# A change to a kernel

A Trainium2 kernel in raw Bass. Each change is traced through the code before it is run; then its result is given, and at the end why.

## The inputs

From the reference program:

~~~python
D_MODEL = 2048
BATCH = 1
SEQ = 256
DEPTH = 1
GRID_W = 64
WIN_R = 8
WIN_C = 16
ATTN_HEADS = 8
HEAD_DIM = 128
D_ATTN = ATTN_HEADS * HEAD_DIM
D_CONV = D_MODEL // 2
CONV_WIDTH = 31
CONV_PAD = CONV_WIDTH // 2
D_FF = -(-8 * D_MODEL // (3 * 256)) * 256
EPS = 1e-6
IN_SPLITS = [D_ATTN, D_ATTN, D_ATTN, D_CONV, D_CONV, D_MODEL, D_MODEL]
N_IN = sum(IN_SPLITS)
DEPTH_2 = 2
SB_HEADS = 8
SB_HEAD_DIM = 128
SB_WIDTH = SB_HEADS * SB_HEAD_DIM
POOL_WINDOWS = (2, 4, 8, 16)
POOL_GROUPS = len(POOL_WINDOWS)
POOL_WIDTH = D_MODEL - SB_WIDTH
POOL_GROUP_DIM = POOL_WIDTH // POOL_GROUPS
MIX_WIDTH = SB_WIDTH + POOL_WIDTH
EVEN_IN = 4 * SB_WIDTH + 2 * POOL_WIDTH
BLOCK_Q = 128
RWKV_HEAD_DIM = 64
RWKV_HEADS = D_MODEL // RWKV_HEAD_DIM
DECAY_LORA = 96
ICLR_LORA = 96
GN_EPS = 64e-5
L2_EPS = 1e-12
LN_EPS = 1e-5
DEEPNORM_ALPHA = (2 * DEPTH_2) ** 0.25
DEEPNORM_BETA = (8 * DEPTH_2) ** -0.25
N_EVEN = (DEPTH_2 + 1) // 2
N_ODD = DEPTH_2 // 2
_drawn_inputs = setup_inputs
def setup_inputs(seed=0):
    out = dict(first_inputs(seed))
    for name, value in second_inputs(seed + 1).items():
        if name != "x":
            out[name + "_2"] = value
    return out
def setup_inputs(seed=0):
    import zlib
    import numpy as np
    out = dict(_drawn_inputs(seed))
    spreads = {}
    factors = {'conv_ln_b': 3.09,
     'od_w1_2': 8.0,
     'od_w2_2': 8.0,
     'od_a0_2': 7.508,
     'od_k_k_2': 30.801,
     'od_k_a_2': 5.575,
     'od_gn_w_2': 6.726,
     'od_gn_b_2': 25.154}
    for name, (base, spread) in spreads.items():
        noise = np.random.default_rng([zlib.crc32(name.encode()), seed]).standard_normal(out[name].shape)
        drawn = base * np.exp(spread * noise) if base else spread * noise
        out[name] = __import__('jax').numpy.asarray(drawn.astype(out[name].dtype))
    for name, factor in factors.items():
        out[name] = (out[name] * factor).astype(out[name].dtype)
    return out
~~~

## The kernel

This version passes the check below. Parts that the changes do not touch are left out, as marked.

~~~python
from contextlib import ExitStack
import numpy as np
import concourse.bass as bass
from concourse import mybir
F32 = mybir.dt.float32
F32R = mybir.dt.float32r
ALU = mybir.AluOpType
ACT = mybir.ActivationFunctionType
AX = mybir.AxisListType
P = 128
NT = 256
DM = 2048
DT = 16
# ... lines 14 to 55 left out
UNITS, SLABS, U0, N0, U1 = [], [], {}, {}, {}
for _n, _ss in ORDER:
    U0[_n], N0[_n] = len(UNITS), len(SLABS)
# ... lines 59 to 81 left out
    for n, (name, _) in enumerate(SLABS):
# ... lines 83 to 92 left out
for _m, _ in UNITS:
# ... lines 94 to 99 left out
    for u, (n, _) in enumerate(UNITS):
# ... lines 101 to 108 left out
LANDING = _landings()
# ... lines 110 to 130 left out
def rep(ap, n):
    return ap.unsqueeze(1).to_broadcast([ap.shape[0], n, ap.shape[1]])
def fl(b):
    return b.rearrange("p a b -> p (a b)")
TAKES = {"job": 6, "norm": 3}
def _chains():
    todo = []
    for c in range(5):
        for h in range(2):
            if c < 4:
                todo += [("job", c, 2 * h), ("job", c, 2 * h + 1)]
            if c:
                todo.append(("norm", c - 1, h))
    items, turns, left, ended, norms = [[], [], []], [], [0, 0, 0], set(), set()
    alive, held = [0, 1, 2], [None, None, None]
    while alive:
        for k in range(3):
# ... lines 148 to 158 left out
            need = [("job", c, 2 * g), ("job", c, 2 * g + 1)] if kind == "norm" else [("job", c - 1, g)] if c else []
# ... lines 160 to 164 left out
            if kind == "norm":
                norms.add(len(turns))
            turns.append(k)
            left[k] -= 1
            if not left[k]:
                ended.add(held[k])
# ... lines 171 to 174 left out
def _counts_of_chains():
    base, state, outs, bonus, normed = [], {}, {}, {}, {}
    for k in range(3):
        at, rows = [0, 0, 0, 0], []
        for kind, c, g in CHAIN[k]:
            rows.append(tuple(at))
# ... lines 181 to 188 left out
        rows.append(tuple(at))
        base.append(rows)
    return base, state, outs, bonus, normed
# ... lines 192 to 200 stand in the diff
            ("lora1", k + 1, 18, 1), ("kk", k + 19, 6, 1), ("kk", k + 26, 3, 1), ("kk", k + 33, 3, 1),
            ("lora2", k + 11, 8, 1), ("lora2", k + 19, 8, 1), ("mix1", k + 3, 8, 1),
            ("decay", k + 27, 16, 1),
# ... lines 204 to 207 left out
    at = [[] for _ in range(NU)]
    for task, first, units, n in rows:
# ... lines 210 to 214 left out
EARLY = (U0["w_gate_up"], U0["ev_w_in"])
# ... lines 216 to 223 left out
SEMS = """vec xc0 xc1 xc2 xc3 cst bias raw0 raw1 raw2 raw3 raw4 hi lo unit lh ev eva val dr0 dr1 dr2 dr3 th tl
sq sq_add st rt rs filled z ga aw cv at_vt at_vc at_pe at_act at_dve cn_pe cn_act cn_dve c_h c_l mg mh ml
# ... lines 226 to 230 left out
def build_block(nc, d, out):
    ctx = ExitStack()
    with ctx:
# ... lines 234 to 258 left out
        def C(name):
            o, w = CST[name]
            return cst[:, o:o + w]
# ... lines 262 to 272 left out
        SB = [ctx.enter_context(nc.psum_tensor(f"SB{i}", [P, 512], F32))[:] for i in range(4)]
# ... lines 274 to 279 left out
        bias = blk("bias", 8, 0, [P, 8, 6, 64])
# ... lines 281 to 287 left out
        ga = blk("ga", 7, 0, [P, DT, NT])
        gb = blk("gb", 8, 0, [P, DT, NT])
        sg = blk("sg", 8, 12288, [P, 4, NT])
# ... lines 291 to 342 left out
        be, ka = BKW[:, :, 0, :], BKW[:, :, 1, :]
# ... lines 344 to 393 left out
        def sync_program(e):
# ... lines 395 to 398 left out
            for i, (n, ku) in enumerate(UNITS):
                name, sl = SLABS[n]
                if W0 <= i < WS:
                    e.wait_ge(s["unit"], PRIOR[i] + 1)
                    to, done = dw[(i - W0) % 8], s[f"dr{(i - W0) // 2 % 4}"]
                else:
                    m = NTH[i]
                    k, _, prior = LANDING[m]
# ... lines 407 to 424 left out
        def scalar_program(e):
            def split(u):
                for i in range(SPLIT[u - 1] if u else 0, SPLIT[u]):
# ... lines 428 to 430 left out
                    k, uses, _ = LANDING[m]
                    e.wait_ge(s[f"raw{k}"], 32 * uses)
                    if PRIOR[i] >= 0:
                        e.wait_ge(s["unit"], PRIOR[i] + 1)
# ... lines 435 to 454 left out
            def stream(name, empty=None, tiles=None, turn=None, late=None):
                for u in range(U0[name], U1[name]):
# ... lines 457 to 468 left out
                    if u in ENDS:
                        n = ENDS[u]
                        empty(n, SLABS[n][1], n - N0[name])
# ... lines 472 to 474 left out
                    if late and u in ENDS:
                        late(ENDS[u], ENDS[u] - N0[name])
                    side(u)
            def emptied(n):
                key, count = EMPTIED[n]
                e.wait_ge(s[key], count)
            def low(n, o):
                e.wait_ge(s["unit"], END[n] + 1)
                e.copy(o, two(n, 1)).then_inc(s["lh"], 1)
            def scale1():
                yield
                for q in range(4):
# ... lines 487 to 496 stand in the diff
                        e.wait_ge(s["vec"], 16)
                    if i % 4 == 0:
                        e.wait_ge(s[f"xc{i // 4}"], 16)
                    e.activation(uH[:, i, :], x[:, i, :], ACT.Copy, scale=V("g_pre", i)).then_inc(s["th"], 1)
            def empty_in(n, sl, j):
                if sl < 8:
                    low(n, qk[:, 2 * sl:2 * sl + 2, :])
# ... lines 504 to 518 stand in the diff
                    else:
                        o = gq(sl - 28)
                        e.wait_ge(s["z"], 4)
# ... lines 522 to 524 left out
                    e.wait_ge(s["val"], j + 1)
                    e.activation(o, o, ACT.Sigmoid).then_inc(s["ga"], 1)
            def attention(hh):
# ... lines 528 to 530 left out
                for h in range(4 * hh, 4 * hh + 4):
# ... lines 532 to 534 left out
                    for tk in range(2):
                        e.activation(s_[:, tk, :], s_[:, tk, :], ACT.Exp, bias=mx[:, tk:tk + 1], scale=1.0,
# ... lines 537 to 547 left out
            def conv_norm():
# ... lines 549 to 557 left out
                e.activation(rsB, SB[1][:, 0:256], ACT.Sqrt, bias=C("eps")[:, 0:1], scale=1.0 / 1024).then_inc(s["cn_act"], 1)
                yield
                e.wait_ge(s["cn_dve"], 3)
                for j in range(8):
                    e.activation(csq[:, j, :], acc[:, j, :], ACT.Silu, bias=V("cln_b", j), scale=V("cln_g", j)).then_inc(s["cn_act"], 1)
# ... lines 563 to 570 left out
            def empty_conv(n, sl, j):
# ... lines 572 to 578 left out
                e.copy(mH[:, 2 * j:2 * j + 2, :], ga[:, 2 * j:2 * j + 2, :]).then_inc(s["mh"], 1)
            def empty_post(fb, sqb, total, key):
                def empty(n, sl, j):
# ... lines 582 to 585 left out
                    emptied(n)
# ... lines 587 to 591 left out
            def inverse_root(o, i, eps, scale, done, count):
                e.activation(o, i, ACT.Ln, bias=C("eps")[:, eps:eps + 1], scale=scale).then_inc(s[done], 1)
# ... lines 594 to 598 left out
            def u2_tile(i):
                if i < DT:
                    if i == 0:
                        e.wait_ge(s["unit"], U1["w_out"])
                    e.wait_ge(s["h1"], i + 1)
                    e.activation(u2H[:, i, :], x[:, i, :], ACT.Copy, scale=V("g_fpre", i)).then_inc(s["th"], 1)
            def scale2():
                yield
                yield
                for q in range(4):
                    e.wait_ge(s["h1"], 4 * q + 4)
                    e.activation(sq2[:, 4 * q:4 * q + 4, :], x[:, 4 * q:4 * q + 4, :], ACT.Square).then_inc(s["sq"], 1)
                    yield
# ... lines 612 to 621 stand in the diff
                e.activation(sgf[:, b, :], sgf[:, b, :], ACT.Silu).then_inc(s["silu"], 1)
            def high_gu(g):
                b = slice(2 * (g % 2), 2 * (g % 2) + 2)
                e.wait_ge(s["hm"], g + 1)
                e.copy(hH[:, 2 * g:2 * g + 2, :], hf[:, b, :]).then_inc(s["hh"], 1)
            def empty_gu(n, sl, j):
                g, b = j // 2, slice(2 * (j // 2 % 2), 2 * (j // 2 % 2) + 2)
                if sl < 22:
# ... lines 630 to 639 stand in the diff
                        e.wait_ge(s["hl"], g - 1)
                    low(n, hf[:, b, :])
                    if g:
                        high_gu(g)
            def x_tile(i):
                if i < DT:
                    if i == 0:
                        e.wait_ge(s["unit"], U1["w_down"])
                    e.wait_ge(s["h2"], i + 1)
                    e.copy(xH[:, i, :], x[:, i, :]).then_inc(s["th"], 1)
            def empty_ev(n, sl, j):
                if j == 0:
                    e.wait_ge(s["h2"], DT)
                if sl < 8:
                    low(n, qk2[:, 2 * sl:2 * sl + 2, :])
# ... lines 655 to 661 stand in the diff
                    low(n, o[:, i:i + 2, :])
                    emptied(n)
                    e.activation(o[:, i:i + 2, :], o[:, i:i + 2, :], ACT.Silu).then_inc(s["silu"], 1)
            def sticks(hh):
# ... lines 666 to 668 left out
                for h in range(4 * hh, 4 * hh + 4):
# ... lines 670 to 676 left out
                    e.activation(l_, a_, ACT.Ln, bias=C("ones")[:, 0:1], scale=1.0).then_inc(s["sk_act"], 1)
# ... lines 678 to 726 left out
            def norm_pair(key, which, i, y, outx, done):
                e.wait_ge(s[key + "_u"], NORMED_BY["times", i // 2])
                for k in (i, i + 1):
                    e.activation(outx[:, k, :], y[:, k, :], ACT.Identity, bias=V("ln_b", 16 * which + k),
# ... lines 731 to 737 left out
            def mix(m, which, to, free):
                if free:
                    e.wait_ge(s["unit"], free)
# ... lines 741 to 751 left out
            def halves():
                for r in range(9):
                    if r < 8:
                        e.wait_ge(s["unit"], W1 - 8 + 2 * (r // 2) + 2)
# ... lines 756 to 774 left out
            def lora2():
                for j, bname in enumerate(("w0", "a0")):
                    for i in range(0, DT, 2):
# ... lines 778 to 780 left out
                        for k in range(2):
                            b_ = b[:, 256 * k:256 * k + 256]
                            if j == 0:
                                o_ = rh[:, i + k, :]
                            else:
                                o_, b_ = be[:, 4 * (i + k):4 * (i + k) + 4, :], b_.rearrange("p (c t) -> p c t", c=4)
                            e.activation(o_, b_, ACT.Sigmoid, bias=V(bname, i + k)).then_inc(s["lo_w"], 1)
# ... lines 788 to 829 left out
            def empty_k(n, sl, j):
                e.wait_ge(s["unit"], END[n] + 1)
# ... lines 832 to 835 left out
            def empty_v(n, sl, j):
# ... lines 837 to 845 left out
                e.wait_ge(s["unit"], END[n] + 1)
# ... lines 847 to 858 left out
            def job(k, n, c, g):
                t_ = sets[k]
                p0, a0, _, _ = BASE[k][n]
# ... lines 862 to 879 left out
            def norm(k, n, c, h):
                p0, a0, d0, _ = BASE[k][n]
                o_, q = rh[:, 8 * h:8 * h + 8, 64 * c:64 * c + 64], fl(sets[k]["M34"].rearrange("p j h t -> p (j h) t"))
                e.wait_ge(s[f"jd{k}"], d0 + 1)
                e.activation(q.rearrange("p (j t) -> p j t", j=8), o_, ACT.Square).then_inc(s[f"ja{k}"], 1)
# ... lines 885 to 887 left out
                e.activation(q, banks[k][1], ACT.Ln, bias=C("eps")[:, 2:3], scale=1.0 / 64).then_inc(s[f"ja{k}"], 1)
# ... lines 889 to 904 left out
            tasks = {"scale1": scale1(), "attention0": attention(0), "attention1": attention(1),
                     "conv_norm": conv_norm(), "scale2": scale2(), "sticks0": sticks(0), "sticks1": sticks(1),
# ... lines 907 to 913 left out
            stream("w_in", empty_in, lambda u: [u_tile(i) for i in tile_range(u, 4)])
# ... lines 915 to 917 left out
            split(U0["w_gate_up"])
            post_rt("p1")
            u2_tile(0)
            stream("w_gate_up", empty_gu, around_split("w_gate_up", u2_tile, 1))
# ... lines 922 to 938 left out
        def vector_program(e):
            def tt(o, a, b, op):
                return e.tensor_tensor(o, a, b, op)
# ... lines 942 to 966 left out
            def stream(name, empty, tiles=None, turn=None, behind=None):
                for u in range(U0[name], U1[name]):
# ... lines 969 to 978 left out
                    if u in ENDS:
                        n = ENDS[u]
                        empty(n, SLABS[n][1], n - N0[name])
# ... lines 982 to 984 left out
                    if behind and u - 1 in ENDS and ENDS[u - 1] >= N0[name]:
                        behind(ENDS[u - 1] - N0[name])
                    side(u)
            def emptied(n):
                key, count = EMPTIED[n]
                e.wait_ge(s[key], count)
            def high(n, o):
# ... lines 992 to 998 stand in the diff
                    if q > 1:
                        e.wait_ge(s["sq_add"], 4 * norm + q - 1)
                    tt(x_[:, 0:4, :], x_[:, 0:4, :], x_[:, 4 * q:4 * q + 4, :], ALU.add).then_inc(s["sq_add"], 1)
                    if q < 3:
# ... lines 1003 to 1015 stand in the diff
                    if i == 1:
                        e.wait_ge(s["vec"], 16)
                    if i % 4 == 1:
                        e.wait_ge(s[f"xc{i // 4}"], 16)
# ... lines 1020 to 1032 stand in the diff
                elif sl < 12:
                    o_ = vF[:, 2 * sl - 16:2 * sl - 14, :]
                elif sl < 16:
                    o_ = z[:, 2 * sl - 24:2 * sl - 22, 15:271]
                elif sl < 20:
                    o_ = sg[:, 2 * (sl % 2):2 * (sl % 2) + 2, :]
                elif sl < 28:
                    o_ = ga[:, 2 * sl - 40:2 * sl - 38, :]
# ... lines 1041 to 1056 stand in the diff
                    e.wait_ge(s["z"], j // 2 + 1)
                    ts(acc[:, j, :], z[:, j, 0:256], vec[:, o_ + j * 31:o_ + j * 31 + 1], V("b_dw", j),
                       ALU.mult, ALU.add).then_inc(s["cv"], 1)
                    for tap in range(1, 31):
                        e.wait_ge(s["cv"], 31 * j + tap)
                        stt(acc[:, j, :], z[:, j, tap:tap + 256], vec[:, o_ + j * 31 + tap:o_ + j * 31 + tap + 1],
                            acc[:, j, :], ALU.mult, ALU.add).then_inc(s["cv"], 1)
# ... lines 1064 to 1066 left out
                tt(csq[:, 0:4, :], acc[:, 0:4, :], acc[:, 4:8, :], ALU.add).then_inc(s["cv"], 1)
                e.wait_ge(s["cv"], 249)
                tt(csq[:, 0:2, :], csq[:, 0:2, :], csq[:, 2:4, :], ALU.add).then_inc(s["cv"], 1)
                yield
            def attention(hh):
# ... lines 1072 to 1075 left out
                yield
                for h in range(4 * hh, 4 * hh + 4):
                    b, s_, mx = SB[h % 2], sc[h % 2], S8[:, 2 * (h % 2):2 * (h % 2) + 2]
# ... lines 1079 to 1085 stand in the diff
                    e.wait_ge(s["at_dve"], 8 * h + 2)
                    e.tensor_reduce(mx, s_, AX.X, ALU.max).then_inc(s["at_dve"], 1)
                    e.wait_ge(s["at_dve"], 8 * h + 3)
# ... lines 1089 to 1102 left out
            def conv_norm():
                e.wait_ge(s["cn_act"], 1)
                tt(acc, acc, rep(rsA, 8), ALU.subtract).then_inc(s["cn_dve"], 1)
# ... lines 1106 to 1108 left out
                tt(csq[:, 0:4, :], csq[:, 0:4, :], csq[:, 4:8, :], ALU.add).then_inc(s["cv"], 1)
                e.wait_ge(s["cv"], 251)
                tt(csq[:, 0:2, :], csq[:, 0:2, :], csq[:, 2:4, :], ALU.add).then_inc(s["cv"], 1)
# ... lines 1112 to 1116 left out
                tt(acc, acc, rep(rsB, 8), ALU.mult).then_inc(s["cn_dve"], 1)
# ... lines 1118 to 1123 left out
            def empty_ao(n, sl, j):
                q = slice(2 * j, 2 * j + 2)
                high(n, sc[j % 2])
                emptied(n)
                e.wait_ge(s["ga"], 4 + j + 1)
                tt(ga[:, q, :], ga[:, q, :], sc[j % 2], ALU.mult).then_inc(s["aw"], 1)
            def empty_conv(n, sl, j):
                q = slice(2 * j, 2 * j + 2)
                high(n, sc[j % 2])
                emptied(n)
                e.wait_ge(s["ga"], 13 + j)
                tt(gq(j), gq(j), sc[j % 2], ALU.mult).then_inc(s["aw"], 1)
                e.wait_ge(s["aw"], 8 + j + 1)
                tt(ga[:, q, :], ga[:, q, :], gq(j), ALU.add).then_inc(s["mg"], 1)
                split(END[n])
                e.wait_ge(s["mh"], j + 1)
                tt(mL[:, q, :], ga[:, q, :], mH[:, q, :].bitcast(F32), ALU.subtract).then_inc(s["ml"], 1)
# ... lines 1141 to 1144 left out
            def squares(sqb, total, key):
                def behind(j):
                    if 0 < j < 7:
# ... lines 1148 to 1150 left out
                        tt(total, total, sqb[:, 2 * (j % 2):2 * (j % 2) + 2, :], ALU.add).then_inc(s["sq_sum"], 1)
# ... lines 1152 to 1154 left out
            def post_tile(i, fb, gname, key, done):
                stt(fb[:, i, :], fb[:, i, :], V(gname, i), rsA, ALU.mult, ALU.mult).then_inc(s["p_f"], 1)
                e.wait_ge(s["p_f"], 16 * POST[key] + i + 1)
                tt(x[:, i, :], x[:, i, :], fb[:, i, :], ALU.add).then_inc(s[done], 1)
            def u2_tile(i):
                if i < DT:
                    post_tile(i, f1, "g_post", "p1", "h1")
                if i:
                    e.wait_ge(s["th"], 16 + i)
                    stt(u2L[:, i - 1, :], x[:, i - 1, :], V("g_fpre", i - 1), u2H[:, i - 1, :].bitcast(F32),
# ... lines 1165 to 1175 stand in the diff
                o = (hf if j % 2 else sgf)[:, b, :]
                emptied(N0["w_gate_up"] + j)
                tt(o, o, rep(rsU, 2), ALU.mult).then_inc(s["val"], 1)
                if j % 2:
                    q = slice(2 * g, 2 * g + 2)
                    e.wait_ge(s["val"], 36 + j + 1)
                    e.wait_ge(s["silu"], g + 1)
                    tt(o, sgf[:, b, :], o, ALU.mult).then_inc(s["hm"], 1)
                    e.wait_ge(s["hh"], g + 1)
                    tt(hL[:, q, :], o, hH[:, q, :].bitcast(F32), ALU.subtract).then_inc(s["hl"], 1)
# ... lines 1186 to 1202 left out
            def sticks(hh):
# ... lines 1204 to 1208 left out
                for h in range(4 * hh, 4 * hh + 4):
# ... lines 1210 to 1215 left out
                    tt(l_, l_, st2, ALU.add).then_inc(s["sk_dve"], 1)
                    e.wait_ge(s["sk_dve"], 9 * h + 2)
                    for c in (0, 256):
                        tt(l_[:, c:c + P], l_[:, c:c + P], C("causal"), ALU.mult).then_inc(s["sk_dve"], 1)
# ... lines 1220 to 1227 left out
                    for c in (0, 256):
                        tt(a_[:, c:c + P], a_[:, c:c + P], C("ncausal"), ALU.add).then_inc(s["sk_dve"], 1)
# ... lines 1230 to 1237 left out
            def pool_windows():
# ... lines 1239 to 1242 left out
                for g in range(4):
                    us = pu[:, 2 * g:2 * g + 2, :]
                    emptied(N0["ev_w_in"] + 16 + g)
                    src = us
                    for j in range(g + 1):
                        k = 1 << j
                        e.wait_ge(s["pw"], n)
                        tt(pw[j % 2][:, :, 16:272], src[:, :, 16:272], src[:, :, 16 - k:272 - k], ALU.add).then_inc(s["pw"], 1)
# ... lines 1251 to 1254 left out
                    tt(pf, src[:, :, 16:32], rep(cnt[:, g, :], 2), ALU.mult).then_inc(s["pw"], 1)
# ... lines 1256 to 1279 left out
            def empty_ln(key, y, outx, part, total):
                def empty(n, sl, j):
                    q = slice(2 * j, 2 * j + 2)
                    if j < 6:
# ... lines 1284 to 1287 left out
                        stt(y[:, q, :], outx[:, q, :], ALPHA, y[:, q, :], ALU.mult, ALU.add).then_inc(s[key + "_s"], 1)
                        if j:
# ... lines 1290 to 1292 left out
                            tt(total, total if j > 1 else y[:, 0:2, :], y[:, q, :], ALU.add).then_inc(s["y_sum"], 1)
                    else:
                        e.wait_ge(s[key + "_y"], 1)
                        e.wait_ge(s["lh"], HALVED[n])
                        tt(y[:, q, :], y[:, q, :], two(n, 0), ALU.add).then_inc(s["ev"], 1)
                        emptied(n)
                        tt(y[:, q, :], y[:, q, :], part, ALU.add).then_inc(s[key + "_s"], 1)
                return empty
            def centre(key, y, outx, sqb):
# ... lines 1302 to 1304 left out
                stt(y[:, 12:16, :], outx[:, 12:16, :], ALPHA, rep(rsA, 4), ALU.mult, ALU.subtract).then_inc(s[key + "_y"], 1)
                yield
                e.wait_ge(s[key + "_s"], 6)
                for q in range(3):
                    qs = slice(4 * q, 4 * q + 4)
                    tt(y[:, qs, :], y[:, qs, :], rep(rsA, 4), ALU.subtract).then_inc(s[key + "_y"], 1)
                    yield
                for q in (1, 2):
# ... lines 1313 to 1315 left out
                    tt(sqb[:, 0:4, :], sqb[:, 0:4, :], sqb[:, 4 * q:4 * q + 4, :], ALU.add).then_inc(s["y_sum"], 1)
                e.wait_ge(s["y_sum"], SUMMED[key] + 7)
                tt(sqb[:, 0:2, :], sqb[:, 0:2, :], sqb[:, 2:4, :], ALU.add).then_inc(s["y_sum"], 1)
                yield
                yield
            def less_mean(key, n, y):
                g = LESS_MEAN[n]
                q = slice(g.start, g.stop)
                tt(y[:, q, :], y[:, q, :], rep(rsU, len(g)), ALU.subtract).then_inc(s[key + "_u"], 1)
# ... lines 1325 to 1333 left out
            def norm_steps(key, y):
                for what, n in NORM_STEPS[2:]:
                    if what == "less":
                        less_mean(key, n, y)
                    else:
                        q = slice(2 * n, 2 * n + 2)
                        e.wait_ge(s[key + "_u"], NORMED_BY["less", (n + 1) // 2])
                        tt(y[:, q, :], y[:, q, :], rep(rsB, 2), ALU.mult).then_inc(s[key + "_u"], 1)
                        yield n
            def rest(m, which, p, to):
                for i in (2 * p, 2 * p + 1):
                    e.wait_ge(s["part"], 16 * m + i + 1)
                    stt(to[:, i, 1:256], x[:, i, 0:255], V("mu", 16 * which + i), to[:, i, 1:256],
                        ALU.mult, ALU.add).then_inc(s["mixd"], 1)
# ... lines 1348 to 1351 left out
            def parts_v():
                for q in range(4):
                    qs = slice(4 * q, 4 * q + 4)
                    e.wait_ge(s["unit"], WS - 4 + q + 1)
# ... lines 1356 to 1365 left out
            def zero():
                e.wait_ge(s["unit"], W1 - 4)
# ... lines 1368 to 1370 left out
                e.wait_ge(s["unit"], W1 - 2)
                e.memset(sets[1]["M2"], 0.0).then_inc(s["zero"], 1)
                yield
            def lora1():
                for t in range(18):
                    if t < 16:
                        for n in (2 * t, 2 * t + 1):
                            i, which, dst = n % 16, 1 if n < 16 else 4, lm[n % 4]
                            e.wait_ge(s["lo_part"], n + 1)
                            stt(dst[:, 1:256], x[:, i, 0:255], V("mu", 16 * which + i), dst[:, 1:256],
                                ALU.mult, ALU.add).then_inc(s["lo_rest"], 1)
# ... lines 1382 to 1393 left out
            def decay():
                def un(b):
                    return fl(b).rearrange("p (c t) -> p c t", t=64)
                for q in range(4):
# ... lines 1398 to 1402 left out
                    for i in range(4 * q, 4 * q + 4):
                        e.tensor_tensor_scan(rh[:, i, :], C("reset"), rh[:, i, :], 0.0, ALU.mult, ALU.add).then_inc(s["dec_d"], 1)
                    for i in range(4):
                        ts(tm[:, i, :].rearrange("p (c t) -> p c t", c=4),
                           be[:, 16 * q + 4 * i:16 * q + 4 * i + 4, :], -1.0, V("k_a", 4 * q + i),
                           ALU.add, ALU.mult).then_inc(s["dec_d"], 1)
                    yield
                    e.wait_ge(s["dec_d"], 14 * q + 8)
                    stt(ka[:, qu, :], un(tm), 1.0, ka[:, qu, :], ALU.add, ALU.mult).then_inc(s["dec_d"], 1)
# ... lines 1412 to 1423 left out
            def solve():
                for i in range(8):
                    e.wait_ge(s["sv_pe"], i + 1)
                    tt(X[:, 8 * i:8 * i + 8, :], SB[1 + 2 * (i % 2)].rearrange("p (u s) -> p u s", u=8),
                       rep(C("nlow"), 8), ALU.mult).then_inc(s["sv_dve"], 1)
# ... lines 1429 to 1438 left out
                for r in range(1, 32):
                    for bb in range(2):
# ... lines 1441 to 1446 left out
                        e.tensor_reduce(Xs[:, bb, 0:r, r:r + 1], m, AX.X, ALU.add).then_inc(s["sv_sol"], 1)
# ... lines 1448 to 1466 left out
            def empty_r(n, sl, j):
                e.wait_ge(s["dec_d"], 14 * (j // 2) + 13)
                e.wait_ge(s["unit"], END[n] + 1)
# ... lines 1470 to 1476 left out
            def job(k, n, c, g):
                t_ = sets[k]
                p0, _, d0, _ = BASE[k][n]
# ... lines 1480 to 1482 left out
                for h, b in enumerate((b0, b1)):
                    tt(t_["M34"][:, :, h, :], by_job(b[:, 0:256]), rep(C("incl"), 4), ALU.mult).then_inc(s[f"jd{k}"], 1)
                    tt(t_["M2"][up, :, h, :], by_job(b[up, 256:512]), rep(C("strict")[up], 4), ALU.mult).then_inc(s[f"jd{k}"], 1)
# ... lines 1486 to 1492 left out
                if c < 3:
# ... lines 1494 to 1496 left out
                    if c:
                        tt(q, q, pt, ALU.add).then_inc(s[f"jd{k}"], 1)
# ... lines 1499 to 1503 left out
            def norm(k, n, c, h):
                p0, a0, d0, _ = BASE[k][n]
                es, cs = slice(8 * h, 8 * h + 8), slice(64 * c, 64 * c + 64)
                o_, q = rh[:, es, cs], fl(sets[k]["M34"].rearrange("p j h t -> p (j h) t"))
                e.wait_ge(s[f"jp{k}"], p0 + 1)
                stt(o_, banks[k][0].rearrange("p (j t) -> p j t", j=8), -1.0 / 64, o_, ALU.mult, ALU.add).then_inc(s[f"jd{k}"], 1)
# ... lines 1510 to 1512 left out
                tt(o_, o_, q.rearrange("p (j t) -> p j t", j=8), ALU.mult).then_inc(s[f"jd{k}"], 1)
                e.wait_ge(s[f"jd{k}"], d0 + 2)
                tt(o_, o_, V("gn_w", 8 * h, 8).unsqueeze(2).to_broadcast([P, 8, 64]), ALU.mult).then_inc(s[f"jd{k}"], 1)
                e.wait_ge(s[f"jd{k}"], d0 + 3)
                tt(o_, o_, V("gn_b", 8 * h, 8).unsqueeze(2).to_broadcast([P, 8, 64]), ALU.add).then_inc(s[f"jd{k}"], 1)
# ... lines 1518 to 1520 left out
                tt(o_, o_, vv[:, es, cs], ALU.add).then_inc(s[f"jd{k}"], 1)
                yield
            def chain(k):
                for n, (kind, c, g) in enumerate(CHAIN[k]):
                    yield from (job if kind == "job" else norm)(k, n, c, g)
# ... lines 1526 to 1546 left out
            tasks = {"scale1": square_sums(squ, 0), "bias": bias_task(), "conv": conv(), "attention0": attention(0),
                     "attention1": attention(1), "conv_norm": conv_norm(), "scale2": square_sums(sq2, 1), "sticks0": sticks(0),
# ... lines 1549 to 1555 left out
            stream("w_in", empty_in, lambda u: [u_tile(i) for i in tile_range(u, 5)])
# ... lines 1557 to 1559 left out
            split(U0["w_gate_up"])
            post_rs("p1")
            u2_tile(0)
            stream("w_gate_up", empty_gu, ahead_of_split("w_gate_up", u2_tile, 1))
# ... lines 1564 to 1568 left out
            ts(omu, V("mu", 0, 96), -1.0, 1.0, ALU.mult, ALU.add).then_inc(s["omu"], 1)
# ... lines 1570 to 1577 left out
            e.wait_ge(s["unit"], W1)
# ... lines 1579 to 1584 left out
            for _ in norm_steps("l2", y2):
                pass
        def gpsimd_program(e):
# ... lines 1588 to 1591 left out
            def stream(name, empty=None, tiles=None, turn=None):
                for u in range(U0[name], U1[name]):
# ... lines 1594 to 1597 left out
                            turn(t)
                    if u in ENDS and empty:
                        n = ENDS[u]
# ... lines 1601 to 1608 stand in the diff
                    e.dma_start(wp[g], d["wp"][:, g]).then_inc(s[f"wp{g}"], 16)
                yield
                for g in range(4):
# ... lines 1612 to 1627 left out
            def solve():
# ... lines 1629 to 1641 left out
                for _ in range(24):
# ... lines 1643 to 1668 left out
            def job(k, n, c, g):
                p0, _, _, g0 = BASE[k][n]
# ... lines 1671 to 1673 left out
                else:
                    e.wait_ge(s["ev"], EMPTIED[N0["w_r"] + 7][1])
                    e.wait_ge(s["zero"], 6)
                e.tensor_tensor(t_["U0"], rh[:, ps_, cs], ka[:, 16 * g + c:16 * g + 16:4, :], ALU.mult).then_inc(s[f"jg{k}"], 1)
                e.wait_ge(s[f"jg{k}"], g0 + 1)
                e.tensor_tensor(t_["U0"], t_["U0"], V("r_k", 4 * g, 4).unsqueeze(2).to_broadcast([P, 4, 64]),
                                ALU.mult).then_inc(s[f"jg{k}"], 1)
                for _ in range(6):
                    yield
            def norm(k, n, c, h):
                for _ in range(3):
# ... lines 1685 to 1693 left out
            def chain(k):
                for n, (kind, c, g) in enumerate(CHAIN[k]):
                    yield from (job if kind == "job" else norm)(k, n, c, g)
            def turn(t):
                if t < len(TURNS) and TURNS[t] is not None:
# ... lines 1699 to 1705 stand in the diff
            e.memset(pu, 0.0).then_inc(s["filled"], 1)
            e.dma_start(cnt, d["cnt"]).then_inc(s["cnt"], 16)
            stream("ev_w_in")
            e.wait_ge(s["unit"], U1["ev_w_out"])
# ... lines 1710 to 1718 left out
            for q, later in enumerate((1, 4, 9, 14)):
                e.wait_ge(s["unit"], U0["w_o"] + later)
# ... lines 1721 to 1723 left out
        def tensor_program(e):
            def mm(o, l, r, start, stop):
                return e.matmul(o, l, r, start=start, stop=stop, skip_group_check=True)
            def turned(o, i):
                n = i.shape[0]
                return e.transpose(o, i, C("ident")[0:n, 0:n])
            def stat(o, tiles, start, stop):
                for i, t_ in enumerate(tiles):
                    ins = mm(o, C("ones"), t_, start and i == 0, stop and i == len(tiles) - 1)
# ... lines 1733 to 1737 left out
            def emptied(n):
                key, count = EMPTIED[n]
                e.wait_ge(s[key], count)
            def stream(name, xb, ready, turn=None, behind=None, start=0):
                first, last = N0[name] + start, N0[name] + WEIGHTS[name][1] // 256
                for u in range(U0[name] + start * KUS[name], U1[name]):
# ... lines 1744 to 1746 left out
                    if ku == 0 and n == N0["w_g"] + 7:
                        e.wait_ge(s["ja2"], BASE[2][-1][1])
                        e.wait_ge(s["jd2"], BASE[2][-1][2])
                    elif ku == 0 and before:
                        emptied(before[-1])
# ... lines 1752 to 1754 left out
                    for k in range(4):
# ... lines 1756 to 1761 left out
                        for c in range(2):
                            h = wH[SLOT[u]][:, k, c * P:(c + 1) * P]
                            ins = mm(ps[:, c], h, xb[:, :, kt, :], False, kt == 4 * KUS[name] - 1)
                            if k == 3 and c == 1:
                                ins.then_inc(s["unit"], 1)
                            if turn:
                                for _ in range(behind_tile[2 * k + c]):
# ... lines 1769 to 1779 left out
            def stream_whole(name, x_, ready, slabs=8):
                for u in range(U0[name], U0[name] + slabs * KUS[name]):
                    n, ku = UNITS[u]
                    if ku == 0:
                        emptied(max(m for m in range(n) if PAIR[m] == PAIR[n]))
                    if u % 2 == 0:
                        e.wait_ge(s[f"dr{(u - W0) // 2 % 4}"], 64 * ((u - W0) // 8 + 1))
                    for k in range(4):
                        kt = 4 * ku + k
                        if n == N0[name]:
# ... lines 1790 to 1793 left out
                    ins.then_inc(s["unit"], 1)
# ... lines 1795 to 1797 left out
                    e.wait_ge(s[sem], first + kt + 1)
                return ready
            def kept_busy(n, tile, to):
# ... lines 1801 to 1807 stand in the diff
                stat(psum, [x_[:, i, :] for i in range(2)], True, True).then_inc(s["st"], 1)
                yield
            def attention(hh):
                e.wait_ge(s["val"], 20 if hh else 14)
# ... lines 1812 to 1867 left out
            def sticks(hh):
                emptied(N0["ev_w_in"] + (13 if hh else 5))
# ... lines 1870 to 1880 left out
                for h in range(4 * hh, 4 * hh + 4):
# ... lines 1882 to 1894 left out
                    mm(sf[:, 256:384], C("suffix"), l_[:, 256:384], True, True).then_inc(s["sk_pe"], 1)
# ... lines 1896 to 1898 left out
                    o_ = SB[2][:, 0:256]
                    mm(o_, v2T[:, 0, h * P:(h + 1) * P], a_[:, 0:256], True, False)
                    mm(o_[:, P:256], v2T[:, 1, h * P:(h + 1) * P], a_[:, 256:384], False, True).then_inc(s["sk_pe"], 1)
# ... lines 1902 to 1963 left out
            def kk():
                for q in range(4):
                    yield
                    e.wait_ge(s["kk_a"], 5 * q + 5)
                    for m in range(2):
# ... lines 1969 to 1972 left out
                        mm(SB[2 * m], C("heads"), fl(TQ[0][:, 2 * m:2 * m + 2, :]), True, True).then_inc(s["kk_pe"], 1)
# ... lines 1974 to 2016 left out
            def job(k, n, c, g):
# ... lines 2018 to 2023 left out
                if n:
                    e.wait_ge(ja, a0)
                    e.wait_ge(jd, d0 - 3 if CHAIN[k][n - 1][0] == "norm" else d0)
# ... lines 2027 to 2050 left out
                mm(b0[:, 0:256], C("heads"), fl(U0_), True, True).then_inc(jp, 1)
# ... lines 2052 to 2085 left out
            def norm(k, n, c, h):
                _, a0, d0, _ = BASE[k][n]
# ... lines 2088 to 2090 left out
                e.wait_ge(s[f"jd{k}"], d0 - 3 if CHAIN[k][n - 1][0] == "norm" else d0)
                for g in (2 * h, 2 * h + 1):
                    e.wait_ge(s[f"ja{OUTS[c, g][0]}"], OUTS[c, g][1])
                mm(b0, C("heads"), rh[:, 8 * h:8 * h + 8, 64 * c:64 * c + 64], True, True).then_inc(jp, 1)
                yield
                e.wait_ge(s[f"ja{k}"], a0 + 1)
                mm(b1, C("heads"), fl(sets[k]["M34"].rearrange("p j h t -> p (j h) t")), True, True).then_inc(jp, 1)
# ... lines 2098 to 2102 left out
            def turn(t):
                if t == 0:
                    e.wait_ge(s["ev"], EMPTIED[N0["w_r"] + 7][1])
# ... lines 2106 to 2161 left out
        def _(e):
            sync_program(e)
        @block.scalar
        def _(e):
            scalar_program(e)
        @block.vector
        def _(e):
            vector_program(e)
        @block.gpsimd
        def _(e):
            gpsimd_program(e)
        @block.tensor
        def _(e):
# ... lines 2175 to 2205 left out
def _counts():
    pos = np.arange(1, 17, dtype=np.float32)
    rows = [1.0 / np.minimum(pos, float(w)) for w in (2, 4, 8, 16)]
# ... lines 2209 to 2256 left out
~~~

## The check

Each version is built for the chip and then run in the instruction-level simulator with its race detector on. The run must end, and the outputs must be finite and agree with the reference within bounds. A version can fail by a data race, a semaphore race, a deadlock, NaN or inf, wrong values, a read of memory that it has not written, or a refusal by the build. The simulator fills memory that was never written with NaN and refuses most reads of bytes that still belong to an earlier tile.

## Change 1, to the kernel above

~~~diff
--- before.py
+++ after.py
@@ -192,9 +192,9 @@
 BASE, STATE, OUTS, BONUS, NORMED = _counts_of_chains()
 def _plan():
     i, e, k = U0["w_in"], U0["ev_w_in"], U0["w_k"]
-    rows = [("scale1", i, 11, 1), ("bias", i + 3, 1, 1), ("bias", i + 8, 1, 1), ("attention0", i + 57, 27, 1), ("attention1", i + 84, 27, 1), ("conv", i + 15, 121, 1),
+    rows = [("scale1", i, 15, 1), ("bias", i + 3, 1, 1), ("bias", i + 12, 1, 1), ("bias", i + 14, 1, 1), ("bias", i + 16, 1, 1), ("bias", i + 18, 1, 1), ("attention0", i + 57, 27, 1), ("attention1", i + 84, 27, 1), ("conv", i + 15, 121, 1),
             ("conv_norm", U0["w_attn_o"], 9, 1),
-            ("scale2", U0["w_gate_up"], 11, 1), ("sticks0", e + 25, 27, 1),
+            ("scale2", U0["w_gate_up"], 16, 1), ("sticks0", e + 25, 27, 1),
             ("sticks1", e + 57, 27, 1), ("pool_windows", e + 70, 14, 1), ("pool_mix", e + 62, 1, 1),
             ("pool_mix", e + 83, 1, 1), ("pool_mix", e + 85, 2, 1), ("pool_mix", e + 89, 2, 1), ("pool_mix", e + 93, 2, 1),
             ("pool_mix", U0["ev_w_out"] + 1, 1, 1), ("centre1", U0["ev_w_out"] + 25, 7, 1),
@@ -487,10 +487,18 @@
                     e.wait_ge(s[f"xc{q}"], 16)
                     e.activation(squ[:, 4 * q:4 * q + 4, :], x[:, 4 * q:4 * q + 4, :], ACT.Square).then_inc(s["sq"], 1)
                     yield
-                for _ in range(5):
+                for _ in range(7):
                     yield
                 e.wait_ge(s["st"], 1)
                 e.activation(rsU, SB[0][:, 0:256], ACT.Sqrt, bias=C("eps")[:, 0:1], scale=1.0 / DM).then_inc(s["rt"], 1)
+                yield
+                yield
+                sigmoid_in(2, 16)
+                yield
+            def sigmoid_in(j, sl):
+                o = sg[:, 2 * (sl % 2):2 * (sl % 2) + 2, :]
+                e.wait_ge(s["val"], j + 1)
+                e.activation(o, o, ACT.Sigmoid).then_inc(s["ga"], 1)
             def u_tile(i):
                 if i < DT:
                     if i == 0:
@@ -504,15 +512,15 @@
                 elif sl < 12:
                     low(n, vF[:, 2 * sl - 16:2 * sl - 14, :])
                 elif sl < 16:
-                    e.wait_ge(s["filled"], 1)
+                    e.wait_ge(s["filled"], 3)
                     low(n, z[:, 2 * sl - 24:2 * sl - 22, 15:271])
                 elif sl < 20:
                     o = sg[:, 2 * (sl % 2):2 * (sl % 2) + 2, :]
                     if sl > 17:
                         e.wait_ge(s["z"], sl - 17)
                     low(n, o)
-                    e.wait_ge(s["val"], j + 1)
-                    e.activation(o, o, ACT.Sigmoid).then_inc(s["ga"], 1)
+                    if j > 2:
+                        sigmoid_in(j, sl)
                 else:
                     if sl < 28:
                         o = ga[:, 2 * sl - 40:2 * sl - 38, :]
@@ -612,10 +620,16 @@
                     if q < 2:
                         yield
                 e.preload_act_table_set("sqrt_and_others")
-                yield
-                yield
+                for _ in range(4):
+                    yield
                 e.wait_ge(s["st"], 2)
                 e.activation(rsU, SB[1][:, 0:256], ACT.Sqrt, bias=C("eps")[:, 0:1], scale=1.0 / DM).then_inc(s["rt"], 1)
+                yield
+                silu_gu(0)
+                yield
+                high_gu(0)
+                silu_gu(1)
+                yield
             def silu_gu(g):
                 b = slice(2 * (g % 2), 2 * (g % 2) + 2)
                 e.wait_ge(s["val"], 36 + 2 * g + 1)
@@ -630,10 +644,7 @@
                     if g > 1:
                         e.wait_ge(s["hm"], g - 1)
                     low(n, sgf[:, b, :])
-                    if j == 2:
-                        silu_gu(0)
-                        high_gu(0)
-                    if g:
+                    if g > 1:
                         silu_gu(g)
                 else:
                     if g > 1:
@@ -655,7 +666,7 @@
                 elif sl < 12:
                     low(n, v2F[:, 2 * sl - 16:2 * sl - 14, :])
                 elif 16 <= sl < 20:
-                    e.wait_ge(s["filled"], 3)
+                    e.wait_ge(s["filled"], 8)
                     low(n, pu[:, 2 * sl - 32:2 * sl - 30, 16:272])
                 else:
                     o, i = (sa, 2 * sl - 24) if sl < 16 else (sbg, 2 * sl - 40)
@@ -992,7 +1003,7 @@
                 e.wait_ge(s["lh"], HALVED[n])
                 tt(o, two(n, 0), o, ALU.add).then_inc(s["ev"], 1)
             def square_sums(x_, norm):
-                for _ in range(7):
+                for _ in range(8):
                     yield
                 for q in range(1, 4):
                     e.wait_ge(s["sq"], 4 * norm + q + 1)
@@ -1003,13 +1014,30 @@
                         yield
                 e.wait_ge(s["sq_add"], 4 * norm + 3)
                 tt(x_[:, 0:2, :], x_[:, 0:2, :], x_[:, 2:4, :], ALU.add).then_inc(s["sq_add"], 1)
-            def scale_of(norm):
+                yield
+                yield
+                yield
                 e.wait_ge(s["rt"], norm + 1)
                 e.reciprocal(rsU, rsU).then_inc(s["rs"], 1)
                 e.wait_ge(s["rs"], norm + 1)
-            def scaled_in(n, o_):
-                emptied(n)
+                if norm:
+                    scaled_gu(0)
+                    yield
+                    scaled_gu(1)
+                    scaled_gu(2)
+                else:
+                    for i in range(2):
+                        scaled_in(i, z[:, 2 * i:2 * i + 2, 15:271])
+                    yield
+                    scaled_in(2, sg[:, 0:2, :])
+                yield
+            def scaled_in(j, o_):
+                emptied(N0["w_in"] + j)
                 tt(o_, o_, rep(rsU, 2), ALU.mult).then_inc(s["val"], 1)
+            def gated_z(sl):
+                zs = z[:, 2 * sl - 32:2 * sl - 30, 15:271]
+                e.wait_ge(s["ga"], sl - 15)
+                tt(zs, zs, sg[:, 2 * (sl % 2):2 * (sl % 2) + 2, :], ALU.mult).then_inc(s["z"], 1)
             def u_tile(i):
                 if i:
                     e.wait_ge(s["th"], i)
@@ -1020,13 +1048,17 @@
                     stt(uL[:, i - 1, :], x[:, i - 1, :], V("g_pre", i - 1), uH[:, i - 1, :].bitcast(F32),
                         ALU.mult, ALU.subtract).then_inc(s["tl"], 1)
             def bias_task():
-                e.memset(z, 0.0).then_inc(s["filled"], 1)
+                zf = z.rearrange("p r c -> p (r c)")
+                e.memset(zf[:, 0:15], 0.0).then_inc(s["filled"], 1)
+                e.memset(zf[:, 271:271 + 7 * 286].rearrange("p (r c) -> p r c", c=286)[:, :, 0:30], 0.0).then_inc(s["filled"], 1)
+                e.memset(zf[:, 8 * 286 - 15:8 * 286], 0.0).then_inc(s["filled"], 1)
                 yield
                 b_ = bias.rearrange("p h r c -> p (h r) c")
-                e.wait_ge(s["bias"], 16)
                 e.wait_ge(s["cst"], 16)
-                tt(b_, b_, rep(C("amask"), 48), ALU.add).then_inc(s["filled"], 1)
-                yield
+                for i in range(4):
+                    e.wait_ge(s["bias"], 16 * i + 16)
+                    tt(b_[:, 12 * i:12 * i + 12, :], b_[:, 12 * i:12 * i + 12, :], rep(C("amask"), 12), ALU.add).then_inc(s["filled"], 1)
+                    yield
             def empty_in(n, sl, j):
                 if sl < 8:
                     o_ = qk[:, 2 * sl:2 * sl + 2, :]
@@ -1041,16 +1073,12 @@
                 else:
                     o_ = gq(sl - 28)
                 high(n, o_)
-                if j == 2:
-                    scale_of(0)
-                    for i in range(2):
-                        scaled_in(N0["w_in"] + i, z[:, 2 * i:2 * i + 2, 15:271])
-                if j > 1:
-                    scaled_in(n, o_)
-                if 16 <= sl < 20:
-                    zs = z[:, 2 * sl - 32:2 * sl - 30, 15:271]
-                    e.wait_ge(s["ga"], sl - 15)
-                    tt(zs, zs, o_, ALU.mult).then_inc(s["z"], 1)
+                if j > 2:
+                    scaled_in(j, o_)
+                if j == 3:
+                    gated_z(16)
+                if 17 <= sl < 20:
+                    gated_z(sl)
             def conv():
                 o_ = VEC["w_dw"][0]
                 for j in range(8):
@@ -1079,7 +1107,7 @@
                     sm = S8[:, 4 + 2 * (h % 2):6 + 2 * (h % 2)]
                     e.wait_ge(s["at_pe"], 3 * h + 1)
                     if h == 0:
-                        e.wait_ge(s["filled"], 2)
+                        e.wait_ge(s["filled"], 7)
                     for tk in range(2):
                         bb = bias[:, h, 2 - 2 * tk:6 - 2 * tk, :].rearrange("p r c -> p (r c)")
                         stt(s_[:, tk, :], b[:, tk * 256:tk * 256 + 256], SCALE, bb, ALU.mult, ALU.add).then_inc(s["at_dve"], 1)
@@ -1165,11 +1193,7 @@
                         ALU.mult, ALU.subtract).then_inc(s["tl"], 1)
             def empty_gu(n, sl, j):
                 high(n, (hf if j % 2 else sgf)[:, 2 * (j // 2 % 2):2 * (j // 2 % 2) + 2, :])
-                if j == 2:
-                    scale_of(1)
-                    scaled_gu(0)
-                    scaled_gu(1)
-                if j > 1:
+                if j > 2:
                     scaled_gu(j)
             def scaled_gu(j):
                 g, b = j // 2, slice(2 * (j // 2 % 2), 2 * (j // 2 % 2) + 2)
@@ -1601,8 +1625,12 @@
                         empty(n, n - N0[name])
                     side(u)
             def bias_task():
-                e.wait_ge(s["raw0"], 96)
-                e.dma_start(bias, d["bias"]).then_inc(s["bias"], 16)
+                yield
+                for i in range(4):
+                    e.wait_ge(s["unit"], 8 + 2 * i)
+                    e.dma_start(bias[:, 2 * i:2 * i + 2], d["bias"][:, 2 * i:2 * i + 2]).then_inc(s["bias"], 16)
+                    if i:
+                        e.wait_ge(s["bias"], 16 * i)
                 yield
             def pool_mix():
                 for g in range(2):
@@ -1699,7 +1727,7 @@
                     next(chains[TURNS[t]])
             tasks = {"bias": bias_task(), "pool_mix": pool_mix(), "decay": decay(), "solve": solve(), "g_back": g_back()}
             chains = [chain(k) for k in range(3)]
-            e.wait_ge(s["xc1"], 16)
+            e.wait_ge(s["unit"], 3)
             e.dma_start(cst, d["cst"]).then_inc(s["cst"], 16)
             stream("w_in")
             e.wait_ge(s["unit"], U1["w_down"])
@@ -1801,7 +1829,7 @@
                 for _ in range(n):
                     mm(to[:, 0:256], tile[:, 0:P], tile[:, 0:256], True, True)
             def scale(x_, psum, norm):
-                for _ in range(10):
+                for _ in range(11):
                     yield
                 e.wait_ge(s["cst"], 16)
                 e.wait_ge(s["sq_add"], 4 * norm + 4)
~~~

### Trace

1. Hunks in order.
 - `_plan`: "scale1" 11→15 turns, "bias" turns at 3, 12, 14, 16, 18, "scale2" 11→16.
 - Scalar scale1/`sigmoid_in`: later root from SB[0] into rsU; the sigmoid of sg for slab 2 moves into the task (`val`, `ga`).
 - Scalar `empty_in`: `filled` 1→3.
 - Scalar scale2: later root from SB[1]; `silu_gu(0)`, `high_gu(0)` and `silu_gu(1)` move into the task.
 - `empty_gu`: silu only from g=2.
 - `empty_ev`: `filled` 3→8.
 - Vector `square_sums`: takes in the reciprocal and the first scalings; adds `gated_z`.
 - `bias_task`: three border memsets of z and four mask adds.
 - Vector `empty_in` and `empty_gu`: start at j=3.
 - Attention: `filled` 2→7.
 - GpSimd: one bias DMA becomes four, all on semaphore `bias`; cst DMA waits on `unit` 3 instead of `xc1`.
 - Tensor `scale`: 10→11 yields.

2. scale1 turns.
 - Scalar: turn 0 is empty, 1-4 are squares, 5-11 are empty, 12 takes `st` 1 and writes rsU, 13 is empty, 14 runs `sigmoid_in(2, 16)`.
 - Vector: 0-7 are empty, 8 and 9 add q=1 and 2, 10 adds q=3 and the final pair (`sq_add` 4), 11-12 are empty, 13 takes the reciprocal and scales slabs 0 and 1, 14 scales slab 2.
 - Tensor: 0-10 are empty; turn 11 waits `sq_add` 4 and gives `st`.
 - The order 10→11→12→13→14 points forwards only, and 15 turns cover it.

3. Do the border memsets cover z? Rows are 286 wide. `zf[:, 0:15]` is the left edge of row 0. The second view starts at 271 and takes 30 columns in each of 7 rows, so it covers the right edge of row r and the left edge of row r+1. The third takes the last 15. The interior 15:271 is written by `low`, then by `high` and `scaled_in`. The scalar engine waits `filled` 3 before `low`, and the vector `high` waits `lh`, so later tap reads also have the memsets behind a semaphore. This closes.

4. `filled` totals: 3 memsets, 4 mask adds, then the GpSimd memset of pu, making 8. Attention waits 7 and `empty_ev` waits 8. The pu memset follows `unit` at `U1["w_down"]`, long after the vector engine passed 7. No mix of increments meets either wait early.

5. Can conv starve? Its first step, at turn 15, waits `z` 1, which now comes from `gated_z(16)` in the empty of j=3. With four units per slab, slab 3 ends at unit 15, and `empty` stands before `side(u)` in the stream. That is the right way round if `ENDS` maps the end unit itself; the definition of `ENDS` is left out. `behind` tests `ENDS[u - 1] >= N0[name]`, which fits a map without delay. The order of the first three slabs is also unseen, so no fault is shown.

6. Gate-up turns.
 - Scalar: `sqrt` at turn 12, `silu_gu(0)` at 13, `high_gu(0)` then `silu_gu(1)` at 14.
 - Vector: reciprocal and `scaled_gu(0)` at 13 (`val` 37), then at 14 `scaled_gu(1)`, which waits `silu` 1, gives `hm` 1 and waits `hh` 1. The scalar `high_gu(0)` waits only `hm` 1 and gives `hh` 1.
 - `scaled_gu(2)` then gives `val` 39, exactly what `silu_gu(1)` waits for. There is no cycle.
 - sgf[0:2] is rewritten at j=4 behind `hm` 1. This closes.

7. `gated_z(16)` reads sg[0:2] after `ga` 1, and slab sl=18 overwrites that half only after `z` 1. sl=17 uses the other half. `ga` keeps its order, slab 2 then slab 3.

8. The cst DMA now waits `unit` 3. The printed consumers are the tensor `scale` at turn 11 and the vector bias task at turn 12, both later. Earlier tensor lines are partly left out; nothing printed needs cst before unit 3.

9. Bias pieces. DMA i writes heads 2i and 2i+1, which are rows 12i to 12i+11 of the (h r) view. The vector add i touches the same 12 rows, so shapes and indices agree.

10. Are the four bias DMAs ordered on their one semaphore? GpSimd's second bias turn has no yield inside the loop, so it issues:
 - wait `unit` 8; DMA 0, `bias` += 16
 - wait `unit` 10; DMA 1, `bias` += 16; wait `bias` 16
 - wait `unit` 12; DMA 2; wait `bias` 32
 - wait `unit` 14; DMA 3; wait `bias` 48

 The line `if i: e.wait_ge(s["bias"], 16 * i)` stands after `dma_start`. When DMA 1 is issued, nothing has waited for DMA 0. `unit` 10 comes from matmuls, and none of those depends on bias. DMAs 0 and 1 may both be in flight.

11. Does one queue order them? The Trainium skill's DMA page says completion is not FIFO per issuing engine and that two DMAs through one engine are not ordered. It also warns that two in-flight DMAs sharing one semaphore let a wait for the first pass on increments of the second. So `bias` ≥ 16 can be met by DMA 1, or by a mixture.

12. Who relies on that value? The vector task at turn 12 does `e.wait_ge(s["bias"], 16 * i + 16)` with i=0, then adds the mask into heads 0-1, the bytes of DMA 0. Its other order comes from `cst`, which says nothing of DMA 0. GpSimd's own wait for 16 is ambiguous in the same way. In the middle trip, DMA 2 goes out after only `bias` 16, so the wait for 32 can again be filled by DMAs 1 and 2 in part. Only the wait for 64 is unambiguous. The old code had one DMA and one wait for 16. Elsewhere the kernel gives some parallel loads their own semaphores, as with `s[f"wp{g}"]` and `xc0` to `xc3`.

13. Could the vector engine reach its wait only after DMA 0 is known complete? Its turn 12 needs neither GpSimd's post-DMA wait nor anything that follows it, so no edge closes this.

14. Weighing. The turn counts, z borders, gate-up handshakes and `filled` counts close as printed. The unseen `ENDS` leaves a small deadlock risk at conv. The shared `bias` semaphore is a fault by construction: intermediate waits can be met by different increments, and the same ambiguity would expose the mask add to unlanded bytes. The detector should first meet it as a semaphore race near unit 10 to 12 of w_in, unless it takes DMAs of one queue as completing in order. The forecast is a semaphore race.

Verdict before the run: it fails with a semaphore race (chance of passing: 32 in 100).

### Result

The version failed with a semaphore race.

~~~text
SemaphoreRace: Pool (I-11113) waits for semaphore $106 s_bias >= 16, which can be met by Pool (I-11109) (incremented it to 16) and also by Pool (I-11111) (incremented it to 32): on hardware the wait may pass after either.
~~~

## Trying a fix

Steps 10 to 12 found this. Pool's wait for `s_bias` >= 16 is the one behind DMA 1; I-11109, reaching 16, is DMA 0, and I-11111, reaching 32, is DMA 1. Waiting before each `dma_start` orders every later increment after the counted ones, also for the vector waits.

~~~diff
--- before.py
+++ after.py
@@ -1629,7 +1629,7 @@
                 for i in range(4):
                     e.wait_ge(s["unit"], 8 + 2 * i)
-                    e.dma_start(bias[:, 2 * i:2 * i + 2], d["bias"][:, 2 * i:2 * i + 2]).then_inc(s["bias"], 16)
                     if i:
                         e.wait_ge(s["bias"], 16 * i)
+                    e.dma_start(bias[:, 2 * i:2 * i + 2], d["bias"][:, 2 * i:2 * i + 2]).then_inc(s["bias"], 16)
                 yield
             def pool_mix():
~~~

DMA i now goes out only after `bias` reached 16 * i, so each wait for 16, 32 or 48 has one possible set of increments; the vector waits gain from the same order. The four pieces, counts and turns stay. No wait is added, only moved, and each counts DMAs already issued, so no cycle appears. What remains is a fault hidden behind this one, such as the memory under `bias` now that the `raw0` wait is gone. A pass is likely. Chance of passing: 77 in 100.

The patched version passed the check.

The pass confirms the forecast: with the wait ahead of `dma_start` the race is gone, and no fault showed under `bias` without the `raw0` wait; the patched version was not run on a chip. The patch cures the fault and keeps the four pieces. It gives up the overlap of two bias DMAs in flight, which a semaphore per piece would have kept.

## Why change 1 failed

An increment that a wait did not count is safe if it is ordered after that wait, or after the increments that the wait counted. DMA 1's increment was ordered after neither: DMA 1 was issued ahead of GpSimd's wait for 16, and nothing had waited for DMA 0. The Trainium skill's DMA page adds that completion is not FIFO per issuing engine. Before the change one DMA and one wait for 16 left nothing to confuse.

A chip could be harmed: the vector engine could add `amask` to bytes of heads 0 and 1 that DMA 0 then overwrites, losing the mask there. That is not run.

The trace in hindsight. The forecast of the trace was right. Steps 10 to 12 decided it, and they hold. The blamed wait is GpSimd's own, which step 12 calls "ambiguous in the same way".

Step 8's list of the printed readers of cst is incomplete: the scalar root at turn 12 also reads `C("eps")`. It stands behind `st` 1, which the tensor engine gives only after its own wait for `cst`, so the omission does no harm. Step 5 rested on the left-out definition of `ENDS`, and step 8 on partly left-out tensor lines. The patched version passed with those lines unchanged, which settles in the simulator the doubts about the conv turn and the later cst DMA. The failing run's message settles step 14's other doubt, whether the detector takes DMAs of one queue as completing in order: for these two DMAs' increments of `bias`, at this wait, it does not.

To carry over. When one DMA is split into several that share a completion semaphore, check for each wait short of the total that every increment it does not count is ordered after that wait or after the increments it counted. Waiting for the earlier count before the next `dma_start` is one way to get that order; a semaphore per piece, or a single wait for the total, needs no such order.
